# A change to a kernel

A Trainium2 kernel in raw Bass. Each change is traced through the code before it is run; then its result is given, and at the end why.

## The inputs

From the reference program:

~~~python
D_MODEL = 1024
BATCH = 1
SEQ = 256
DEPTH = 2
CHUNK = 64
SSM_WIDTH = D_MODEL // 4
SSM_GROUP = 16
SSM_GROUPS = SSM_WIDTH // SSM_GROUP
SSM_STATE = 64
GMLP_WIDTH = D_MODEL // 4
GMLP_HEADS = 4
GMLP_HEAD_DIM = GMLP_WIDTH // GMLP_HEADS
GMLP_WINDOW = 128
DIFF_WIDTH = D_MODEL // 2
DIFF_HEADS = 4
DIFF_VDIM = DIFF_WIDTH // DIFF_HEADS
DIFF_QK_DIM = DIFF_VDIM // 2
MIX_WIDTH = SSM_WIDTH + GMLP_WIDTH + DIFF_WIDTH
IN_COLS = SSM_WIDTH + 2 * GMLP_WIDTH + 3 * DIFF_WIDTH
D_FF = ((8 * D_MODEL // 3 + 127) // 128) * 128
CONV_WIDTH = 3
ROPE_THETA = 10000.0
Q_BLOCK = 128
EPS = 1e-6
DEPTH_2 = 1
HEAD_DIM = 64
BRANCH_WIDTH = D_MODEL // 2
A_GROUPS = ((128, 1), (512, 4), (2048, 16))
A_HEADS = BRANCH_WIDTH // HEAD_DIM
B_HEADS = BRANCH_WIDTH // HEAD_DIM
B_KV_HEADS = B_HEADS // 4
M_HEADS = 4
M_HEAD_DIM = BRANCH_WIDTH // M_HEADS
N_MEM = 256
GRID_W = 64
NORM_EPS = 1e-6
NEG_INF = -1e30
N_BRANCHES = 3
A_QKV = 3 * len(A_GROUPS) * A_HEADS * HEAD_DIM
def setup_inputs(seed=0):
    out = dict(first_inputs(seed))
    for name, value in second_inputs(seed + 1).items():
        if name != "x":
            out[name + "_2"] = value
    return out
def setup_inputs(seed=0):
    import zlib
    import numpy as np
    out = dict(_drawn_inputs(seed))
    spreads = {}
    factors = {'ssm_a_re': 64.0,
     'ssm_a_im': 22.256,
     'ssm_log_dt': 25.032,
     'ssm_b_re': 30.064,
     'ssm_b_im': 31.32,
     'ssm_c_re': 30.632,
     'ssm_c_im': 32.224,
     'ssm_b_glu': 46.296,
     'gmlp_v_g': 5.421,
     'gmlp_b_s': 4.666,
     'q_norm_g': 4.05,
     'k_norm_g': 4.53,
     'lambda_k1': 8.0,
     'subln_g': 3.681,
     'ffn_norm_g': 2.832,
     'b_merge_2': 14.395,
     'q_norm_2': 40.289,
     'k_norm_2': 58.074,
     'g_mem_2': 22.798,
     'conv_b': 2.998,
     'g_pre_2': 3.488,
     'w_br_a_2': 8.0,
     'g_post_2': 8.0}
    for name, (base, spread) in spreads.items():
        noise = np.random.default_rng([zlib.crc32(name.encode()), seed]).standard_normal(out[name].shape)
        drawn = base * np.exp(spread * noise) if base else spread * noise
        out[name] = __import__('jax').numpy.asarray(drawn.astype(out[name].dtype))
    for name, factor in factors.items():
        out[name] = (out[name] * factor).astype(out[name].dtype)
    return out
~~~

## The kernel

This version passes the check below. Parts that the changes do not touch are left out, as marked.

~~~python
from contextlib import ExitStack
import math
import numpy as np
import concourse.bass as bass
from concourse import mybir
P = 128
TOK, TT = 256, 2
D, KD = 1024, 8
LAYERS = 2
GROUPS, GCH, STATE = 16, 16, 64
ST = GROUPS * STATE // P
QKD, VD, DH = 64, 128, 4
FF = 2816
FT = FF // P
UNITS = FT // 2
HD, AH, NG, BH, MH, MD = 64, 8, 3, 8, 4, 128
# ... lines 17 to 19 left out
RAW, RING = 5, 5
# ... lines 21 to 23 left out
CHUNKS = [("km", 8, 512), ("vm", 8, 512)]
for _l in range(LAYERS):
    CHUNKS += [(f"ssm_u{_l}", 8, 256), (f"q{_l}", 8, 512), (f"k{_l}", 8, 512), (f"v{_l}", 8, 512),
# ... lines 27 to 33 stand in the diff
NAMES = [c[0] for c in CHUNKS]
# ... lines 35 to 40 stand in the diff
    c = chunk(name)
    return FIRST[c] + PAIRS[c]
BRANCH_ORDER = [b + str(n) for n in range(2) for b in "abm"]
A_CHUNKS = [f"a{w}{g}" for w in "qkv" for g in range(NG)] + ["ga"]
SILU_ORDER = ["gb", "gm", "ga"]
EMPTIED = {"km": [("mem_ev", 2)], "vm": [("mem_ev", 4)], "mq": [("mq_ev", 2)], "bq": [("bqn_ready", 2)],
# ... lines 47 to 60 left out
    EMPTIED[A_CHUNKS[_n]] = [("rot_terms", 4 * _n + 4)]
# ... lines 62 to 65 left out
    EMPTIED[SILU_ORDER[_n]] = [("silu_ready", 2 * _n + 2)]
BUF = []
for _n in NAMES:
    BUF.append(1 - BUF[-1] if BUF else 0)
def buf(name):
    return BUF[chunk(name)]
# ... lines 72 to 83 left out
def build(nc, weights, x, mem, cols, rows, lams, bmerge, consts, amask, bexp, cexp, wst, wglu, out, upto=99):
    with ExitStack() as ctx:
        def sbt(stack, name, shape, dt=F32):
            return stack.enter_context(nc.sbuf_tensor(name, shape, dt))
        sems = {}
        def sem(name):
            if name not in sems:
                sems[name] = ctx.enter_context(nc.semaphore(name))
            return sems[name]
        raw = sbt(ctx, "raw", [P, RAW, 1024])
        whi = sbt(ctx, "whi", [P, RING, 1024], F32R)
        wlo = sbt(ctx, "wlo", [P, RING, 1024], F32R)
        xres = sbt(ctx, "xres", [P, TT, D])
        xn = sbt(ctx, "xn", [P, TT, D])
        xth = sbt(ctx, "xth", [P, KD, TOK], F32R)
        xtl = sbt(ctx, "xtl", [P, KD, TOK], F32R)
# ... lines 100 to 104 left out
        ssq = sbt(ctx, "ssq", [P, 8, 4])
        ssm1 = sbt(ctx, "ssm1", [P, 8, 2])
        rstd = sbt(ctx, "rstd", [P, 8, 2])
# ... lines 108 to 126 left out
        ident = cs("ident")
# ... lines 128 to 165 left out
        hth = sbt(ffs, "hth", [P, FT, TOK], F32R)
        htl = sbt(ffs, "htl", [P, FT, TOK], F32R)
# ... lines 168 to 173 left out
        sm2 = sbt(two, "sm2", [P, 2, NG * TOK])
        pT2 = sbt(two, "pT2", [P, 2, 2 * NG, P])
        rt = sbt(two, "rt", [P, TT, 512])
        brow = rt
        gat = sbt(two, "gat", [P, 3, TT, 512])
# ... lines 179 to 185 left out
        bv = sbt(bm, "bv", [P, TT, P])
# ... lines 187 to 199 left out
        PJ = [ctx.enter_context(nc.psum_tensor(f"PJ{i}", [P, TT, 512], F32)) for i in range(2)]
        S0, S1, T0, T1 = (ctx.enter_context(nc.psum_tensor(n, [P, 512], F32)) for n in ("S0", "S1", "T0", "T1"))
# ... lines 202 to 204 left out
        hi_ready, lo_ready, pair_used = sem("hi_ready"), sem("lo_ready"), sem("pair_used")
# ... lines 206 to 263 left out
        def _(sp):
# ... lines 265 to 298 left out
                            sp.wait_ge(sem("silu_ready"), 6)
# ... lines 300 to 314 left out
        def post_rotate(eng, l, s, products):
            mine = [x for x in range(ST) if (x in POOL_POST) == (s in POOL_POST)]
            name = "state_ready_pool" if s in POOL_POST else "state_ready"
            before = len(mine) * l + mine.index(s)
# ... lines 319 to 323 left out
            eng.wait_ge(sem(name + "_p"), 2 * before + 2)
            eng.tensor_tensor(bu[:, s, 0, :], products[:, 0, 0, :], products[:, 1, 1, :], ALU.subtract).then_inc(sem(name), 1)
            eng.tensor_tensor(bu[:, s, 1, :], products[:, 0, 1, :], products[:, 1, 0, :], ALU.add).then_inc(sem(name), 1)
        DB = [(0, (0, 1, 2, 3)), (1, (0, 1)), (1, (2, 3))]
        DBANKS = [(S0, S1), (T0, T1), (S0, S1)]
        EXPS = [8, 12, 16]
        BM = [("b", h, t) for h in range(BH) for t in range(TT)] + [("m", h, t) for h in range(MH) for t in range(TT)]
        F2, F3 = FIRST[chunk("aq0")], FIRST[chunk("mg0")]
        def bm_slots(n):
            return [k for k in range(len(BM) + 2) if 1 + 3 * k // 2 == n]
        def a_slots(n):
# ... lines 335 to 364 stand in the diff
                before = [i for i in range(c) if BUF[i] == BUF[c]]
                per = 1024 // cw
                for j in (range(PAIRS[c]) if pairs is None else pairs):
                    if j == 0 and before:
                        for s, n in EMPTIED[NAMES[before[-1]]]:
# ... lines 370 to 376 stand in the diff
                    pe.wait_ge(sem("cst_landed"), 16)
                if n >= 1:
# ... lines 379 to 391 left out
                    pe.wait_ge(sem("mix_lo"), 4 * (l + 1))
# ... lines 393 to 396 left out
            for l in range(LAYERS):
# ... lines 398 to 426 left out
                def scores(b):
                    t, heads = DB[b]
                    n = P * (t + 1)
                    if b == 2:
                        pe.wait_ge(sem("da_exp"), 16 * l + EXPS[0])
# ... lines 432 to 438 left out
                def prob_transposes(b):
                    pe.wait_ge(sem("da_w"), 3 * l + b + 1)
                    if b == 2:
                        pe.wait_ge(sem("da_pt"), 3 * l + 1)
                    for i in range(4):
                        m = pe.transpose(PJ[buf(f"v{l}")][:, b % 2, i * P:(i + 1) * P], sm[:, b % 2, 1, i * P:(i + 1) * P], ident)
                    m.then_inc(sem("da_tr"), 1)
                def values(b):
                    t, heads = DB[b]
                    pe.wait_ge(sem("da_pt"), 3 * l + b + 1)
                    for i, h in enumerate(heads):
                        for k in range(t + 1):
                            m = pe.matmul(PJ[buf(f"gmlp{l}")][:, t, h * VD:(h + 1) * VD], pT[:, b % 2, i * (t + 1) + k, :],
                                          v_sb[:, k, h * VD:(h + 1) * VD], start=(k == 0), stop=(k == t), skip_group_check=True)
                    m.then_inc(sem("da_pv"), 1)
# ... lines 454 to 459 left out
                project(f"gmlp{l}", pairs=[2, 3])
                scores(2)
                prob_transposes(0)
                for s, n in EMPTIED[f"gmlp{l}"]:
                    pe.wait_ge(sem(s), n)
# ... lines 465 to 479 stand in the diff
                        s = 4 * ct + j
                        mine = [x for x in range(ST) if (x in POOL_POST) == (s in POOL_POST)]
                        pe.wait_ge(sem("state_ready_pool" if s in POOL_POST else "state_ready"), 2 * (len(mine) * l + mine.index(s) + 1))
                        for c in range(2):
# ... lines 484 to 494 stand in the diff
                        bank = (S1, T0)[f // 2]
# ... lines 496 to 524 stand in the diff
                for t in range(TT):
# ... lines 526 to 537 stand in the diff
                    pe.wait_ge(sem("bm_exp"), k)
                if br == "b":
                    a, b = (h % 2) * HD, (h % 2 + 1) * HD
                    m = pe.matmul(S0[:, 0:TOK], bqT[a:b, h // 2, t * P:(t + 1) * P], bkT[a:b, h // 4, :], start=True, stop=True)
# ... lines 542 to 561 left out
            pe.wait_ge(sem("bv_ready"), 2)
# ... lines 563 to 638 left out
            for nm in BRANCH_ORDER:
                b = "bma".index(nm[0])
                project("br" + nm, xh=oth[:, 4 * b:4 * b + 4, :], xl=otl[:, 4 * b:4 * b + 4, :],
                        ready=(sem("o_lo"), 2 * b, 1))
# ... lines 643 to 654 left out
        def _(act):
            at = [0]
            def hi_upto(n):
                while at[0] < min(n, stop_pair):
                    p = at[0]
                    act.wait_ge(raw_landed[p % RAW], 16 * (p // RAW + 1))
                    if p >= RING:
                        act.wait_ge(pair_used, p - RING + 1)
                    act.activation(whi[:, p % RING, :], raw[:, p % RAW, :], ACT.Copy).then_inc(hi_ready, 1)
                    at[0] += 1
            stop_pair = FIRST[chunk("mq")] if upto == 1 else NPAIRS
            n_sq = [0]
            def squares(n, src, t, half):
                if n_sq[0]:
                    act.wait_ge(sem("ssq_ready"), n_sq[0])
                n_sq[0] += 1
                act.activation(sqs[:, :], src[:, t, half * 512:(half + 1) * 512], ACT.Square,
                               accum_out=ssq[:, n, 2 * t + half:2 * t + half + 1]).then_inc(sem("ssq_ready"), 1)
# ... lines 673 to 706 left out
            for l in range(LAYERS):
# ... lines 708 to 743 left out
                act.wait_ge(sem("ssq_ready"), n_sq[0])
# ... lines 745 to 749 left out
                def exps(b):
                    t, heads = DB[b]
# ... lines 752 to 759 left out
                                           accum_out=st_[:, b, 4 + c, i:i + 1]).then_inc(sem("da_exp"), 1)
# ... lines 761 to 780 left out
                act.wait_ge(sem("mix_tr"), 2 * l + 1)
                act.wait_ge(pair_used, end_pair(f"gmlp{l}"))
                act.copy(xth[:, 2:4, :], S0[:, :]).then_inc(sem("mix_hi"), 1)
                act.wait_ge(sem("mix_tr"), 2 * l + 2)
                act.copy(xth[:, 4:6, :], S1[:, :]).then_inc(sem("mix_hi"), 1)
                act.copy(xth[:, 6:8, :], T0[:, :]).then_inc(sem("mix_hi"), 1)
                act.wait_ge(sem("glu_done"), l + 1)
                for f in range(2):
                    act.activation(md[:, 1, f, :], S0[:, f * TOK:(f + 1) * TOK], ACT.Tanh, scale=0.5,
                                   bias=hb[:, 2 * l + f:2 * l + f + 1]).then_inc(sem("tanh_ready"), 1)
                act.wait_ge(sem("glu_prod"), l + 1)
# ... lines 792 to 801 stand in the diff
                    c = chunk(f"up{l}_{j}")
                    act.wait_ge(pair_used, FIRST[c] + PAIRS[c])
                    if UNITS * l + j >= 2:
                        act.wait_ge(sem("gated"), UNITS * l + j - 1)
# ... lines 806 to 809 left out
                def unit_gelu(j):
                    act.wait_ge(sem("conv_d"), 4 * (UNITS * l + j + 1))
                    act.activation(acc[:, j % 2, 0:2, :], acc[:, j % 2, 0:2, :], ACT.Gelu_apprx_tanh).then_inc(sem("ffn_gelu"), 1)
                def unit_hi(j):
                    act.wait_ge(sem("gated"), UNITS * l + j + 1)
                    act.copy(hth[:, 2 * j:2 * j + 2, :], gtd[:, j % 2, :, :]).then_inc(sem("ht_hi"), 1)
                for j in range(UNITS + 1):
# ... lines 817 to 820 left out
                    if j > 0:
                        unit_hi(j - 1)
                        if j < UNITS:
                            hi_upto(end_pair(f"up{l}_{j}") + 5)
                    if j < UNITS:
# ... lines 826 to 854 stand in the diff
                if i == 1:
# ... lines 856 to 871 stand in the diff
                    hi_upto(F2 + n + 3)
                    if j == 1 and c >= 7:
                        g = c - 7
                        act.wait_ge(pair_used, end_pair(f"av{g}"))
                        for t in range(TT):
                            act.copy(va[:, g, t, :], PJ[buf(f"av{g}")][:, t, :]).then_inc(sem("av_ready"), 1)
                    if 1 <= c <= 6 and j >= 2:
# ... lines 879 to 881 left out
                        act.copy(aqT[:, w, g, 2 * (j - 2):2 * (j - 2) + 2, :], S1[:, :]).then_inc(sem("a_ev"), 1)
# ... lines 883 to 887 left out
                                act.wait_ge(sem("silu_ready"), 4)
# ... lines 889 to 925 left out
            for i in range(2):
# ... lines 927 to 929 left out
                for t in range(TT):
                    act.wait_ge(sem("ssq_ready"), n_sq[0])
                    n_sq[0] += 1
                    act.activation(sqs[:, :], PJ[buf(nm)][:, t, :], ACT.Square,
                                   accum_out=ssq[:, 6, 2 * t + i:2 * t + i + 1]).then_inc(sem("ssq_ready"), 1)
        @block.gpsimd
        def _(pool):
# ... lines 937 to 939 left out
            def link(ins):
                steps[0] += 1
                ins.then_inc(sem("pool_chain"), 1)
                pool.wait_ge(sem("pool_chain"), steps[0])
            def power(out_, in_, n, width, signal):
# ... lines 945 to 953 stand in the diff
                if ST * l + s:
                    pool.wait_ge(sem("pre_rot"), 2 * (ST * l + s))
# ... lines 956 to 962 left out
                pool.tensor_tensor(bu[:, s, 0, :], mp[:, 0, 0, :], mp[:, 1, 1, :], ALU.add).then_inc(sem("pre_rot"), 1)
# ... lines 964 to 994 left out
                        pool.wait_ge(sem("ht_lo"), UNITS * l + j - 1)
# ... lines 996 to 1039 left out
        def _(dve):
# ... lines 1041 to 1043 left out
            def link(ins):
                steps[0] += 1
                ins.then_inc(sem("dve_chain"), 1)
                dve.wait_ge(sem("dve_chain"), steps[0])
            def lo_upto(n):
                while at[0] < min(n, stop_pair):
                    p = at[0]
                    dve.wait_ge(hi_ready, p + 1)
                    dve.tensor_tensor(wlo[:, p % RING, :], raw[:, p % RAW, :], whi[:, p % RING, :].bitcast(F32),
# ... lines 1053 to 1060 stand in the diff
                for f in range(KD):
                    dve.wait_ge(sem("xt_hi"), KD * n + f // 2 * 2 + 2)
                    dve.scalar_tensor_tensor(out=xtl[:, f, :], in0=AUX[f // 2][:, (f % 2) * TOK:(f % 2 + 1) * TOK],
                                             scalar=col(g, o + f, 1), in1=xth[:, f, :].bitcast(F32),
# ... lines 1065 to 1131 left out
            for l in range(LAYERS):
# ... lines 1133 to 1158 left out
                            m.then_inc(sem("dve_chain"), 1)
                            dve.wait_ge(sem("dve_chain"), steps[0])
# ... lines 1161 to 1173 left out
                        dve.tensor_tensor(t2, q8, sg, ALU.mult).then_inc(sem("dve_chain"), 1)
                        dve.tensor_tensor(q8, q8, cg, ALU.mult).then_inc(sem("dve_chain"), 1)
                        steps[0] += 2
                        dve.wait_ge(sem("dve_chain"), steps[0])
                        dve.tensor_tensor(o8[:, :, 0:32], q8[:, :, 0:32], t2[:, :, 32:64], ALU.subtract).then_inc(sem("rope_ready"), 1)
                        dve.tensor_tensor(o8[:, :, 32:64], q8[:, :, 32:64], t2[:, :, 0:32], ALU.add).then_inc(sem("rope_ready"), 1)
                def ssm_scan(s):
                    dve.wait_ge(sem("pre_rot"), 2 * (ST * l + s + 1))
                    r = sp_[:, 3, 8 * l + s:8 * l + s + 1].to_broadcast([P, TOK])
                    for c in range(2):
                        dve.tensor_tensor_scan(bu[:, s, c, :], r, bu[:, s, c, :], 0.0, ALU.mult, ALU.add).then_inc(sem("scanned"), 1)
                    if s in POOL_POST:
                        return
                    dve.wait_ge(sem("scanned"), 2 * (ST * l + s + 1))
                    post_rotate(dve, l, s, md[:, 1:3, :, :])
                def batch_max(b):
                    t, heads = DB[b]
# ... lines 1191 to 1195 left out
                def combine(b):
                    k = len(DB[b][1])
                    dve.wait_ge(sem("da_exp"), 16 * l + EXPS[b])
                    link(dve.reciprocal(st_[:, b, 6:8, 0:k], st_[:, b, 4:6, 0:k]))
                    link(dve.scalar_tensor_tensor(out=st_[:, b, 7, 0:k], in0=st_[:, b, 7, 0:k], scalar=nlam[:, l:l + 1],
                                                  in1=st_[:, b, 4, 0:k], op0=ALU.mult, op1=ALU.mult))
                    p1 = sm[:, b % 2, 1, :].rearrange("p (h n) -> p h n", h=k)
                    link(dve.tensor_tensor(p1, p1, wide(st_[:, b, 7, 0:k], 512 // k, 2), ALU.mult))
                    dve.tensor_tensor(sm[:, b % 2, 1, :], sm[:, b % 2, 1, :], sm[:, b % 2, 0, :], ALU.add).then_inc(sem("da_w"), 1)
                def out_scale(t):
                    dve.wait_ge(sem("da_pv"), 3 * l + (1 if t == 0 else 3))
                    for b in ((0,) if t == 0 else (1, 2)):
                        k = len(DB[b][1])
                        a = DB[b][1][0] * VD
                        o = xn[:, t, a:a + k * VD].rearrange("p (h n) -> p h n", h=k)
                        i = PJ[buf(f"gmlp{l}")][:, t, a:a + k * VD].rearrange("p (h n) -> p h n", h=k)
                        m = dve.tensor_tensor(o, i, wide(st_[:, b, 6, 0:k], VD, 2), ALU.mult)
                        if b == 1:
                            link(m)
                    m.then_inc(sem("da_o"), 1)
# ... lines 1216 to 1228 left out
                combine(0)
                c = chunk(f"gmlp{l}")
                dve.wait_ge(sem("gr_ready"), l + 1)
                dve.wait_ge(sem("qk_tr"), 2 * (l + 1))
                for t in range(TT):
# ... lines 1234 to 1254 stand in the diff
                                             in1=T1[:, f * TOK:(f + 1) * TOK], op0=ALU.mult, op1=ALU.add).then_inc(sem("ypre_ready"), 1)
                dve.wait_ge(sem("osq_ready"), 2 * (l + 1))
                dve.wait_ge(sem("hr_ready"), 2 * (l + 1))
                dve.tensor_reduce(hss[:, 0:8], hsq[:, :, :].rearrange("p t (g d) -> p (t g) d", g=4), AX.X, ALU.add)\
                   .then_inc(sem("oss_ready"), 1)
                dve.wait_ge(sem("mix_tr"), 2 * l + 1)
                dve.wait_ge(sem("mix_hi"), 4 * l + 1)
                dve.tensor_tensor(xtl[:, 2:4, :], S0[:, :].rearrange("p (f d) -> p f d", f=2), xth[:, 2:4, :].bitcast(F32),
                                  ALU.subtract).then_inc(sem("mix_lo"), 1)
# ... lines 1264 to 1270 left out
                for i, bank in enumerate((S1, T0)):
                    dve.tensor_tensor(xtl[:, 4 + 2 * i:6 + 2 * i, :], bank[:, :].rearrange("p (f d) -> p f d", f=2),
                                      xth[:, 4 + 2 * i:6 + 2 * i, :].bitcast(F32), ALU.subtract).then_inc(sem("mix_lo"), 1)
                dve.wait_ge(sem("tanh_ready"), 2 * (l + 1))
                dve.scalar_tensor_tensor(out=md[:, 2, :, :], in0=md[:, 1, :, :], scalar=1.0, in1=md[:, 0, :, :],
                                         op0=ALU.add, op1=ALU.mult).then_inc(sem("glu_prod"), 1)
                dve.wait_ge(sem("mix_hi"), 4 * (l + 1))
                dve.scalar_tensor_tensor(out=xtl[:, 0:2, :], in0=md[:, 2, :, :], scalar=0.5, in1=xth[:, 0:2, :].bitcast(F32),
                                         op0=ALU.mult, op1=ALU.subtract).then_inc(sem("mix_lo"), 1)
# ... lines 1280 to 1291 stand in the diff
                    c = chunk(f"up{l}_{j}")
                    n0 = 4 * (UNITS * l + j)
                    for tap, sh in ((1, 1), (0, 2)):
                        for i in range(4):
# ... lines 1296 to 1300 left out
                            dve.scalar_tensor_tensor(
# ... lines 1302 to 1304 left out
                                op0=ALU.mult, op1=ALU.add).then_inc(sem("conv_m" if tap == 1 else "conv_d"), 1)
                def unit_lo(j):
                    dve.wait_ge(sem("ht_hi"), UNITS * l + j + 1)
                    dve.tensor_tensor(htl[:, 2 * j:2 * j + 2, :], gtd[:, j % 2, :, :], hth[:, 2 * j:2 * j + 2, :].bitcast(F32),
                                      ALU.subtract).then_inc(sem("ht_lo"), 1)
                for j in range(UNITS + 1):
                    if j < UNITS:
                        lo_upto(end_pair(f"up{l}_{j}") + 3)
                        unit_taps(j)
# ... lines 1314 to 1331 stand in the diff
                    m = dve.tensor_reduce(hss[:, heads * t:heads * t + heads], squares_(t).rearrange("p (g d) -> p g d", g=heads),
                                          AX.X, ALU.add)
# ... lines 1334 to 1339 stand in the diff
                    g8 = source(t).rearrange("p (g d) -> p g d", g=heads)
                    x8 = temp(t, 0).rearrange("p (g d) -> p g d", g=heads)
                    dve.tensor_tensor(x8, g8, wide(hr[:, which, heads * t:heads * t + heads], HD, 2), ALU.mult).then_inc(sem(sems_[0]), 1)
                dve.wait_ge(sem(sems_[0]), 2)
                for t in range(TT):
                    x8 = temp(t, 0).rearrange("p (g d) -> p g d", g=heads)
                    t8 = temp(t, 1).rearrange("p (g d) -> p g d", g=heads)
                    link(dve.tensor_tensor(t8, x8, wide(tabq[:, 2 * which + 1, t, :], heads), ALU.mult))
                    link(dve.tensor_tensor(x8, x8, wide(tabq[:, 2 * which, t, :], heads), ALU.mult))
                    x16 = temp(t, 0).rearrange("p (g d) -> p g d", g=2 * heads)
                    t16 = temp(t, 1).rearrange("p (g d) -> p g d", g=2 * heads)
                    for o in outs(t, x16, t16):
                        o16, xx, tt_ = o
                        dve.tensor_tensor(o16[:, :, 0:16], xx[:, :, 0:16], tt_[:, :, 16:32], ALU.subtract).then_inc(sem(sems_[1]), 1)
                        dve.tensor_tensor(o16[:, :, 16:32], xx[:, :, 16:32], tt_[:, :, 0:16], ALU.add).then_inc(sem(sems_[1]), 1)
# ... lines 1355 to 1362 stand in the diff
                    for c in range(2):
# ... lines 1364 to 1382 stand in the diff
                dve.wait_ge(pair_used, end_pair(nm))
                if c:
# ... lines 1385 to 1460 left out
            for i, b in enumerate(BRANCH_ORDER):
# ... lines 1462 to 1467 left out
                for t in range(TT):
                    g = gt[:, t, at_:at_ + 512]
                    o = merged[:, t, 512 * n:512 * n + 512] if b[0] == "a" else g
                    dve.scalar_tensor_tensor(out=o, in0=g, scalar=1.0, in1=PJ[buf(nm)][:, t, :],
                                             op0=ALU.add, op1=ALU.mult).then_inc(sem("y_gated"), 1)
            for i in range(4):
                dve.wait_ge(sem("m_hi"), i + 1)
                dve.scalar_tensor_tensor(out=xtl[:, 2 * i:2 * i + 2, :], in0=AUX[i][:, :].rearrange("p (f n) -> p f n", f=2),
                                         scalar=0.5, in1=xth[:, 2 * i:2 * i + 2, :].bitcast(F32),
                                         op0=ALU.mult, op1=ALU.subtract).then_inc(sem("m_lo"), 1)
            for i in range(2):
                nm = f"wo{i}"
                lo_upto(end_pair(nm) + 1)
# ... lines 1481 to 1487 stand in the diff
                link(dve.scalar_tensor_tensor(out=xn[:, t, :], in0=xn[:, t, :], scalar=rstd[:, 6, t:t + 1], in1=gpost[:, :],
                                              op0=ALU.mult, op1=ALU.mult))
                dve.tensor_tensor(xn[:, t, :], xn[:, t, :], xres[:, t, :], ALU.add).then_inc(sem("y_ready"), 1)
# ... lines 1491 to 1509 left out
    return np.concatenate(parts, axis=1).astype(np.float32)
# ... lines 1511 to 1514 left out
    return np.where(np.concatenate(parts, axis=1), 0.0, NEG).astype(np.float32)
def layout(i):
    def cut(w, n):
        return w.reshape(w.shape[0] // P, P, w.shape[1])
    tiles = {}
    for l in range(LAYERS):
        w = i["w_in"][l]
        at = 0
        for nm, n in (("ssm_u", 256), ("gmlp", 512), ("q", 512), ("k", 512), ("v", 512)):
# ... lines 1524 to 1530 stand in the diff
            tiles[f"up{l}_{j}"] = np.concatenate([up[:, 256 * j:256 * j + 256], up[:, FF + 256 * j:FF + 256 * j + 256]], 1)
    w = i["w_in_2"][0]
    at = 0
    for nm, n in [(f"a{c}{g}", 512) for c in "qkv" for g in range(NG)] + \
            [("bq", 512), ("bkv", 256), ("mq", 512), ("ga", 512), ("gb", 512), ("gm", 512)] + [(f"mg{j}", 512) for j in range(6)]:
        tiles[nm] = w[:, at:at + n]
# ... lines 1537 to 1543 left out
    for (nm, k, n), first, pairs in zip(CHUNKS, FIRST, PAIRS):
        per = 1024 // n
# ... lines 1546 to 1592 left out
~~~

## The check

Each version is built for the chip and then run in the instruction-level simulator with its race detector on. The run must end, and the outputs must be finite and agree with the reference within bounds. A version can fail by a data race, a semaphore race, a deadlock, NaN or inf, wrong values, a read of memory that it has not written, or a refusal by the build. The simulator fills memory that was never written with NaN and refuses most reads of bytes that still belong to an earlier tile.

## Change 1, to the kernel above

~~~diff
--- before.py
+++ after.py
@@ -27,7 +27,7 @@
                (f"gmlp{_l}", 8, 512), (f"out{_l}_0", 8, 512), (f"out{_l}_1", 8, 512)]
     CHUNKS += [(f"up{_l}_{j}", 8, 512) for j in range(UNITS)]
     CHUNKS += [(f"down{_l}_0", FT, 512), (f"down{_l}_1", FT, 512)]
-CHUNKS += [("mq", 8, 512), ("bq", 8, 512), ("bkv", 8, 256), ("gb", 8, 512), ("gm", 8, 512)]
+CHUNKS += [("mq", 8, 512), ("bq", 8, 512), ("gb", 8, 512), ("bkv", 8, 256), ("gm", 8, 512)]
 CHUNKS += [(f"a{w}{g}", 8, 512) for w in "qkv" for g in range(NG)] + [("ga", 8, 512)]
 CHUNKS += [(f"mg{i}", 8, 512) for i in range(6)]
 CHUNKS += [(f"br{b}{n}", 4, 512) for n in range(2) for b in "abm"] + [("wo0", 8, 512), ("wo1", 8, 512)]
@@ -35,6 +35,7 @@
 PAIRS = [k * n // 1024 for _, k, n in CHUNKS]
 FIRST = [sum(PAIRS[:i]) for i in range(len(CHUNKS))]
 NPAIRS = sum(PAIRS)
+OUT_PAIRS = (1, 2, 3, 0)
 def chunk(name):
     return NAMES.index(name)
 def end_pair(name):
@@ -335,30 +336,52 @@
             return [k for k in range(AH * TT + 2) if 4 * k // 3 == n]
         @block.tensor
         def _(pe):
-            def pair_products(p, kt0, banks, fm, xh, xl, cw, last_k):
+            def last_pairs(name, j0, ks, xh, xl):
+                c = chunk(name)
+                for t in range(TT):
+                    for j in range(j0, PAIRS[c]):
+                        p = FIRST[c] + j
+                        if t == 0:
+                            pe.wait_ge(hi_ready, p + 1)
+                            pe.wait_ge(lo_ready, p + 1)
+                        for kk in range(2):
+                            k = 2 * ks[j] + kk
+                            wh, wl = (w[:, p % RING, kk * 512:(kk + 1) * 512] for w in (whi, wlo))
+                            o = PJ[BUF[c]][:, t, :]
+                            h, lw = xh[:, k, t * P:(t + 1) * P], xl[:, k, t * P:(t + 1) * P]
+                            last = j == PAIRS[c] - 1 and kk == 1
+                            pe.matmul(o, h, wh, start=(j == 0 and kk == 0), stop=False, skip_group_check=True)
+                            pe.matmul(o, h, wl, start=False, stop=False, skip_group_check=True)
+                            m = pe.matmul(o, lw, wh, start=False, stop=last, skip_group_check=True)
+                        if t == 1:
+                            m.then_inc(pair_used, 1)
+                    if t == 0:
+                        m.then_inc(sem("tile0_done"), 1)
+            def pair_products(p, kt0, banks, fm, xh, xl, cw, is_first, is_last):
                 r = p % RING
                 n_k = 1024 // cw
                 pe.wait_ge(hi_ready, p + 1)
                 pe.wait_ge(lo_ready, p + 1)
                 for kk in range(n_k):
                     k = kt0 + kk
+                    first, last = is_first and kk == 0, is_last and kk == n_k - 1
                     wh, wl = whi[:, r, kk * cw:(kk + 1) * cw], wlo[:, r, kk * cw:(kk + 1) * cw]
                     if fm:
                         for f in range(cw // P):
                             o = banks[f // 2][:, (f % 2) * TOK:(f % 2 + 1) * TOK]
                             a, b = wh[:, f * P:(f + 1) * P], wl[:, f * P:(f + 1) * P]
-                            pe.matmul(o, a, xh[:, k, :], start=(k == 0 and f % 2 == 0), stop=False, skip_group_check=True)
+                            pe.matmul(o, a, xh[:, k, :], start=(first and f % 2 == 0), stop=False, skip_group_check=True)
                             pe.matmul(o, a, xl[:, k, :], start=False, stop=False, skip_group_check=True)
-                            m = pe.matmul(o, b, xh[:, k, :], start=False, stop=(k == last_k), skip_group_check=True)
+                            m = pe.matmul(o, b, xh[:, k, :], start=False, stop=last, skip_group_check=True)
                     else:
                         for t in range(TT):
                             o = banks[t][:, 0:cw]
                             h, lw = xh[:, k, t * P:(t + 1) * P], xl[:, k, t * P:(t + 1) * P]
-                            pe.matmul(o, h, wh, start=(k == 0), stop=False, skip_group_check=True)
+                            pe.matmul(o, h, wh, start=first, stop=False, skip_group_check=True)
                             pe.matmul(o, h, wl, start=False, stop=False, skip_group_check=True)
-                            m = pe.matmul(o, lw, wh, start=False, stop=(k == last_k), skip_group_check=True)
+                            m = pe.matmul(o, lw, wh, start=False, stop=last, skip_group_check=True)
                 return m
-            def project(name, fm=False, xh=xth, xl=xtl, ready=None, pairs=None):
+            def project(name, fm=False, xh=xth, xl=xtl, ready=None, pairs=None, order=None):
                 c = chunk(name)
                 _, n_k, cw = CHUNKS[c]
                 banks = [PJ[BUF[c]][:, 0, :], PJ[BUF[c]][:, 1, :]]
@@ -370,7 +393,8 @@
                             pe.wait_ge(sem(s), n)
                     if ready:
                         pe.wait_ge(ready[0], ready[1] + (j + 1) * ready[2])
-                    m = pair_products(FIRST[c] + j, j * per, banks, fm, xh, xl, cw, n_k - 1)
+                    m = pair_products(FIRST[c] + j, (order[j] if order else j) * per, banks, fm, xh, xl, cw,
+                                      j == 0, j == PAIRS[c] - 1)
                     m.then_inc(pair_used, 1)
             def norm_transposes(n):
                 if n == 0:
@@ -465,15 +489,21 @@
                 values(0)
                 prob_transposes(1)
                 values(1)
-                prob_transposes(2)
-                values(2)
                 pe.wait_ge(sem("vn_ready"), 2 * (l + 1))
                 pe.wait_ge(sem("wst_ready"), l + 1)
-                pe.wait_ge(sem("da_exp"), 16 * (l + 1))
+                pe.wait_ge(sem("da_exp"), 16 * l + EXPS[1])
                 for h in range(4):
                     m = pe.matmul(T0[:, h * P:(h + 1) * P], wsts[:, h, :], md_vn(h), start=(h == 0), stop=True,
                                   skip_group_check=True)
                 m.then_inc(sem("sgu_done"), 1)
+                prob_transposes(2)
+                values(2)
+                pe.wait_ge(sem("da_exp"), 16 * (l + 1))
+                pe.wait_ge(sem("sgu_ready"), 4 * (l + 1))
+                for f in range(2):
+                    for t in range(TT):
+                        m = pe.transpose(S0[:, f * TOK + t * P:f * TOK + (t + 1) * P], xn[:, t, 512 + f * P:512 + (f + 1) * P], ident)
+                m.then_inc(sem("mix_tr"), 1)
                 pe.wait_ge(sem("cex_ready"), 2 * (l + 1))
                 for ct in range(2):
                     for j in range(4):
@@ -484,11 +514,6 @@
                             m = pe.matmul(T1[32 * j:32 * j + 32, ct * TOK:(ct + 1) * TOK], cex[:, c, s, :], bu[:, s, c, :],
                                           start=(c == 0), stop=(c == 1), skip_group_check=True)
                 m.then_inc(sem("y_done"), 1)
-                pe.wait_ge(sem("sgu_ready"), 4 * (l + 1))
-                for f in range(2):
-                    for t in range(TT):
-                        m = pe.transpose(S0[:, f * TOK + t * P:f * TOK + (t + 1) * P], xn[:, t, 512 + f * P:512 + (f + 1) * P], ident)
-                m.then_inc(sem("mix_tr"), 1)
                 pe.wait_ge(sem("diff_ready"), 2 * (l + 1))
                 for f in range(4):
                     for t in range(TT):
@@ -496,29 +521,33 @@
                         m = pe.transpose(bank[:, (f % 2) * TOK + t * P:(f % 2) * TOK + (t + 1) * P],
                                          xn[:, t, f * P:(f + 1) * P], ident)
                 m.then_inc(sem("mix_tr"), 1)
+                out = dict(ready=(sem("mix_lo"), 4 * l, 1), order=OUT_PAIRS)
+                project(f"out{l}_0", pairs=[0], **out)
                 pe.wait_ge(sem("wglu_landed"), 16 * (l + 1))
                 pe.wait_ge(sem("gelu_ready"), 2 * (l + 1))
-                pe.wait_ge(sem("mix_lo"), 4 * l + 1)
                 for f in range(2):
                     for k in range(2):
                         m = pe.matmul(S0[:, f * TOK:(f + 1) * TOK], wglus[:, k, f * P:(f + 1) * P], md_g(k),
                                       start=(f == 0 and k == 0), stop=(k == 1), skip_group_check=True)
                 m.then_inc(sem("glu_done"), 1)
-                pe.wait_ge(sem("mix_lo"), 4 * (l + 1))
-                project(f"out{l}_0")
-                project(f"out{l}_1")
+                project(f"out{l}_0", pairs=[1, 2, 3], **out)
+                before = [i for i in range(chunk(f"out{l}_1")) if BUF[i] == buf(f"out{l}_1")][-1]
+                for s, n in EMPTIED[NAMES[before]]:
+                    pe.wait_ge(sem(s), n)
+                last_pairs(f"out{l}_1", 0, OUT_PAIRS, xth, xtl)
                 norm_transposes(2 + 2 * l)
                 xt = (sem("xt_lo"), 8 * (2 + 2 * l), 2)
                 for j in range(UNITS):
                     project(f"up{l}_{j}", fm=True, ready=xt)
                 for i in range(2):
-                    project(f"down{l}_{i}", xh=hth, xl=htl, ready=None if i else (sem("ht_lo"), UNITS * l, 1))
+                    project(f"down{l}_{i}", xh=hth, xl=htl, ready=None if i else (sem("ht_lo"), UNITS * l, 1),
+                            pairs=range(FT // 2 - 4 * i))
+                last_pairs(f"down{l}_1", FT // 2 - 4, range(FT // 2), hth, htl)
             if upto == 1:
                 return
             norm_transposes(5)
             project("mq", fm=True, ready=(sem("xt_lo"), 40, 2))
             project("bq")
-            project("bkv")
             project("gb")
             pe.wait_ge(sem("brope_ready"), 4)
             for f in range(4):
@@ -526,12 +555,13 @@
                     m = pe.transpose((T0, T1)[f // 2][:, (f % 2) * TOK + t * P:(f % 2) * TOK + (t + 1) * P],
                                      rt[:, t, f * P:(f + 1) * P], ident)
             m.then_inc(sem("b_tr"), 1)
-            pe.wait_ge(sem("bkrope_ready"), 8)
+            project("bkv")
+            project("gm")
+            pe.wait_ge(sem("bkrope_ready"), 16)
             for f in range(2):
                 for t in range(TT):
                     m = pe.transpose(S0[:, f * TOK + t * P:f * TOK + (t + 1) * P], xn[:, t, 256 + f * P:256 + (f + 1) * P], ident)
             m.then_inc(sem("b_tr"), 1)
-            project("gm")
             def bm_scores(k):
                 br, h, t = BM[k]
                 if k:
@@ -792,10 +822,11 @@
                 act.activation(xth[:, 0:2, :], md[:, 2, :, :], ACT.Copy, scale=0.5).then_inc(sem("mix_hi"), 1)
                 for i in range(2):
                     nm = f"out{l}_{i}"
-                    hi_upto(end_pair(nm) + (1 if i == 0 else RING))
+                    hi_upto(end_pair(nm) + (4 if i == 0 else 1))
                     for t in range(TT):
                         act.wait_ge(sem("resid"), 8 * l + 2 * i + t + 1)
                         squares(2 + 2 * l, xres, t, i)
+                hi_upto(end_pair(nm) + 3)
                 act.wait_ge(pair_used, end_pair(f"out{l}_1"))
                 norm_hi(2 + 2 * l)
                 def unit_first(j):
@@ -826,29 +857,25 @@
                         unit_gelu(j)
                 for i in range(2):
                     nm = f"down{l}_{i}"
-                    hi_upto(end_pair(nm) + (1 if i == 0 else RING))
+                    hi_upto(end_pair(nm) + (4 if i == 0 else 1))
                     for t in range(TT):
                         if l == LAYERS - 1 and upto == 1:
                             continue
                         act.wait_ge(sem("resid"), 8 * l + 4 + 2 * i + t + 1)
                         squares(3 + 2 * l, xres, t, i)
+                hi_upto(end_pair(nm) + 3)
             if upto == 1:
                 return
             act.wait_ge(pair_used, FIRST[chunk("mq")])
             norm_hi(5)
-            hi_upto(end_pair("mq") + 1)
+            hi_upto(end_pair("mq") + 4)
             act.wait_ge(pair_used, end_pair("mq"))
             for t in range(TT):
                 act.copy(mqT[:, 2 * t:2 * t + 2, :], PJ[buf("mq")][:, t, :]).then_inc(sem("mq_ev"), 1)
-            hi_upto(end_pair("bq") + 1)
+            hi_upto(end_pair("bq") + 4)
             act.wait_ge(pair_used, end_pair("bq"))
             for t in range(TT):
                 act.activation(sm2[:, t, 0:512], PJ[buf("bq")][:, t, :], ACT.Square).then_inc(sem("bsq_ready"), 1)
-            hi_upto(end_pair("bkv") + 1)
-            act.wait_ge(pair_used, end_pair("bkv"))
-            for t in range(TT):
-                act.activation(pT2[:, t, 0, :], PJ[buf("bkv")][:, t, 0:P], ACT.Square).then_inc(sem("bksq_ready"), 1)
-                act.copy(bv[:, t, :], PJ[buf("bkv")][:, t, P:2 * P]).then_inc(sem("bv_ready"), 1)
             def gate_tanh(nm, th):
                 i = SILU_ORDER.index(nm)
                 act.wait_ge(pair_used, end_pair(nm))
@@ -856,16 +883,21 @@
                     act.wait_ge(sem("silu_ready"), 2)
                 for t in range(TT):
                     act.activation(th[:, t, 0:512], PJ[buf(nm)][:, t, :], ACT.Tanh, scale=0.5).then_inc(sem("th_ready"), 1)
-            hi_upto(end_pair("gb") + 2)
+            hi_upto(end_pair("gb") + 3)
             act.wait_ge(sem("bhss_ready"), 1)
             gate_tanh("gb", sm2)
             act.wait_ge(sem("b_tr"), 1)
             act.copy(bqT[:, 0:2, :], T0[:, :]).then_inc(sem("b_ev"), 1)
             act.copy(bqT[:, 2:4, :], T1[:, :]).then_inc(sem("b_ev"), 1)
+            hi_upto(end_pair("bkv") + 4)
+            act.wait_ge(pair_used, end_pair("bkv"))
+            for t in range(TT):
+                act.activation(pT2[:, t, 0, :], PJ[buf("bkv")][:, t, 0:P], ACT.Square).then_inc(sem("bksq_ready"), 1)
+                act.copy(bv[:, t, :], PJ[buf("bkv")][:, t, P:2 * P]).then_inc(sem("bv_ready"), 1)
+            hi_upto(end_pair("gm") + 3)
+            gate_tanh("gm", sm2)
             act.wait_ge(sem("b_tr"), 2)
             act.copy(bkT[:, :, :], S0[:, :]).then_inc(sem("b_ev"), 1)
-            hi_upto(end_pair("gm") + 2)
-            gate_tanh("gm", sm2)
             for c, nm in enumerate(A_CHUNKS):
                 for j in range(4):
                     n = 4 * c + j
@@ -945,9 +977,10 @@
                 link(pool.tensor_scalar(out_, in_, 1.0 / width, EPS, ALU.mult, ALU.add))
                 pool.tensor_tensor(out_, out_, mhalf[:, 0:n], ALU.pow).then_inc(sem(signal), 1)
             def norm_rstd(n):
-                pool.wait_ge(sem("ssq_ready"), 4 * (n + 1))
-                link(pool.tensor_tensor(ssm1[:, n, :], ssq[:, n, 0:4:2], ssq[:, n, 1:4:2], ALU.add))
-                power(rstd[:, n, :], ssm1[:, n, :], 2, D, "rstd_ready")
+                for t in range(TT):
+                    pool.wait_ge(sem("ssq_ready"), 4 * n + (2 if n < 2 else 3) if t == 0 else 4 * n + 4)
+                    link(pool.tensor_tensor(ssm1[:, n, t:t + 1], ssq[:, n, 2 * t:2 * t + 1], ssq[:, n, 2 * t + 1:2 * t + 2], ALU.add))
+                    power(rstd[:, n, t:t + 1], ssm1[:, n, t:t + 1], 1, D, "rstd_ready")
             HR_AFTER = ((0, 3), (3, 5))
             def pre_rotate(l, s):
                 pool.wait_ge(sem("bu_ready"), ST * l + s + 1)
@@ -1053,8 +1086,8 @@
                                       ALU.subtract).then_inc(lo_ready, 1)
                     at[0] += 1
             def norm_scale(n, src):
-                dve.wait_ge(sem("rstd_ready"), n + 1)
-                for t in range(TT):
+                for t in range(TT):
+                    dve.wait_ge(sem("rstd_ready"), 2 * n + t + 1)
                     dve.tensor_scalar(xn[:, t, :], src[:, t, :], rstd[:, n, t:t + 1], None, ALU.mult).then_inc(sem("xn_ready"), 1)
             def norm_lo(n):
                 g, o = NORM_GAIN[n]
@@ -1234,21 +1267,21 @@
                     dve.scalar_tensor_tensor(out=xn[:, t, 768:1024], in0=PJ[BUF[c]][:, t, 256:512], scalar=gr[:, l, t:t + 1],
                                              in1=row("vg", 256 * l, 256), op0=ALU.mult, op1=ALU.mult).then_inc(sem("vn_ready"), 1)
                     dve.tensor_copy(ug[:, t, :], PJ[BUF[c]][:, t, 0:256]).then_inc(sem("ug_ready"), 1)
-                ssm_scan(5)
                 combine(1)
                 batch_max(2)
+                ssm_scan(5)
                 out_scale(0)
-                combine(2)
-                ssm_scan(6)
-                out_scale(1)
-                ssm_scan(7)
-                lo_upto(end_pair(f"gmlp{l}") + RING)
                 dve.wait_ge(sem("sgu_done"), l + 1)
                 for h in range(4):
                     dve.scalar_tensor_tensor(out=xn[:, :, 512 + h * 64:576 + h * 64],
                                              in0=T0[:, h * P:(h + 1) * P].rearrange("p (t d) -> p t d", t=TT),
                                              scalar=col("bs", 4 * l + h, 1), in1=ug[:, :, h * 64:(h + 1) * 64],
                                              op0=ALU.add, op1=ALU.mult).then_inc(sem("sgu_ready"), 1)
+                combine(2)
+                ssm_scan(6)
+                ssm_scan(7)
+                out_scale(1)
+                lo_upto(end_pair(f"gmlp{l}") + RING)
                 dve.wait_ge(sem("y_done"), l + 1)
                 for f in range(2):
                     dve.scalar_tensor_tensor(out=md[:, 1, f, :], in0=uT[:, f, :], scalar=col("dskip", 2 * l + f, 1),
@@ -1280,12 +1313,15 @@
                 def residual(nm, i, ahead):
                     c = chunk(nm)
                     lo_upto(end_pair(nm) + ahead)
-                    dve.wait_ge(pair_used, FIRST[c] + PAIRS[c])
                     for t in range(TT):
+                        if i == 1 and t == 0:
+                            dve.wait_ge(sem("tile0_done"), 2 * l + (2 if nm[0] == "d" else 1))
+                        else:
+                            dve.wait_ge(pair_used, FIRST[c] + PAIRS[c])
                         dve.tensor_tensor(xres[:, t, 512 * i:512 * i + 512], PJ[BUF[c]][:, t, :],
                                           xres[:, t, 512 * i:512 * i + 512], ALU.add).then_inc(sem("resid"), 1)
-                residual(f"out{l}_0", 0, 1)
-                residual(f"out{l}_1", 1, RING)
+                residual(f"out{l}_0", 0, 4)
+                residual(f"out{l}_1", 1, 1)
                 norm_scale(2 + 2 * l, xres)
                 norm_lo(2 + 2 * l)
                 def unit_taps(j):
@@ -1314,18 +1350,18 @@
                         lo_upto(end_pair(f"up{l}_{j}") + 4)
                     if j > 0:
                         unit_lo(j - 1)
-                residual(f"down{l}_0", 0, 1)
-                residual(f"down{l}_1", 1, RING)
+                residual(f"down{l}_0", 0, 4)
+                residual(f"down{l}_1", 1, 1)
             if upto == 1:
                 return
             norm_scale(5, xres)
             norm_lo(5)
-            lo_upto(end_pair("mq") + 1)
+            lo_upto(end_pair("mq") + 2)
             aco, asi = (cs(z).rearrange("p (t d) -> p t d", t=TT) for z in ("acos", "asin"))
             for i, (g, tb) in enumerate((("qn2", aco), ("qn2", asi), ("kn2", aco), ("kn2", asi))):
                 dve.tensor_tensor(tabq[:, i, :, :], tb, wide(row(g), TT), ALU.mult).then_inc(sem("tabq_ready"), 1)
-            lo_upto(end_pair("bq") + 1)
-            def head_norm_rope(heads, squares_, source, sq_sem, n_sq, which, temp, outs, sems_):
+            lo_upto(end_pair("bq") + 3)
+            def head_norm_rope(heads, squares_, source, sq_sem, n_sq, which, temp, outs, sems_, lo_ahead):
                 w = heads * HD
                 dve.wait_ge(sem(sq_sem), n_sq)
                 for t in range(TT):
@@ -1334,6 +1370,7 @@
                     if t == 0:
                         link(m)
                 m.then_inc(sem("bhss_ready"), 1)
+                lo_upto(lo_ahead)
                 dve.wait_ge(sem("bhr_ready"), which + 1)
                 dve.wait_ge(sem("tabq_ready"), 4)
                 for t in range(TT):
@@ -1355,8 +1392,7 @@
             head_norm_rope(BH, lambda t: sm2[:, t, 0:512], lambda t: PJ[buf("bq")][:, t, :], "bsq_ready", 2, 0,
                            lambda t, i: xn[:, t, 512 * i:512 * i + 512],
                            lambda t, x, z: [(rt[:, t, :].rearrange("p (g d) -> p g d", g=16), x, z)],
-                           ("bqn_ready", "brope_ready"))
-            lo_upto(end_pair("bkv") + 1)
+                           ("bqn_ready", "brope_ready"), end_pair("bq") + RING)
             def twice(t, x, z):
                 out_ = []
                 for h in range(2):
@@ -1364,19 +1400,20 @@
                         a = 256 + P * h + HD * c
                         out_.append((xn[:, t, a:a + HD].rearrange("p (g d) -> p g d", g=2), x[:, 2 * h:2 * h + 2, :], z[:, 2 * h:2 * h + 2, :]))
                 return out_
+            def silu(nm, th):
+                i = SILU_ORDER.index(nm)
+                for t in range(TT):
+                    dve.wait_ge(sem("th_ready"), 2 * i + t + 1)
+                    dve.scalar_tensor_tensor(out=gat[:, i, t, :], in0=th[:, t, 0:512], scalar=1.0, in1=PJ[buf(nm)][:, t, :],
+                                             op0=ALU.add, op1=ALU.mult).then_inc(sem("silu_ready"), 1)
+            lo_upto(end_pair("gb") + 3)
+            silu("gb", sm2)
+            lo_upto(end_pair("bkv") + 3)
             dve.wait_ge(sem("brope_ready"), 4)
             dve.wait_ge(sem("bv_ready"), 2)
             head_norm_rope(2, lambda t: pT2[:, t, 0, :], lambda t: PJ[buf("bkv")][:, t, 0:P], "bksq_ready", 2, 1,
-                           lambda t, i: xn[:, t, P * i:P * i + P], twice, ("bkn_ready", "bkrope_ready"))
-            def silu(nm, th):
-                i = SILU_ORDER.index(nm)
-                for t in range(TT):
-                    dve.wait_ge(sem("th_ready"), 2 * i + t + 1)
-                    dve.scalar_tensor_tensor(out=gat[:, i, t, :], in0=th[:, t, 0:512], scalar=1.0, in1=PJ[buf(nm)][:, t, :],
-                                             op0=ALU.add, op1=ALU.mult).then_inc(sem("silu_ready"), 1)
-            lo_upto(end_pair("gb") + 2)
-            silu("gb", sm2)
-            lo_upto(end_pair("gm") + 2)
+                           lambda t, i: xn[:, t, P * i:P * i + P], twice, ("bkn_ready", "bkrope_ready"), end_pair("bkv") + RING)
+            lo_upto(end_pair("gm") + 3)
             silu("gm", sm2)
             def rot_terms(c):
                 nm = A_CHUNKS[c]
@@ -1481,7 +1518,7 @@
                 dve.wait_ge(sem("ssq_ready"), 4 * 6 + 2 * i + 2)
                 for t in range(TT):
                     dve.tensor_copy(xn[:, t, 512 * i:512 * i + 512], PJ[buf(nm)][:, t, :]).then_inc(sem("wo_ev"), 1)
-            dve.wait_ge(sem("rstd_ready"), 7)
+            dve.wait_ge(sem("rstd_ready"), 14)
             dve.wait_ge(sem("gpost_landed"), 16)
             dve.wait_ge(sem("wo_ev"), 4)
             for t in range(TT):
@@ -1524,7 +1561,8 @@
             tiles[f"{nm}{l}"] = w[:, at:at + n]
             at += n
         for j in range(2):
-            tiles[f"out{l}_{j}"] = i["w_out"][l][:, 512 * j:512 * j + 512]
+            w_out = i["w_out"][l][:, 512 * j:512 * j + 512].reshape(4, D // 4, 512)
+            tiles[f"out{l}_{j}"] = np.concatenate([w_out[k] for k in OUT_PAIRS], 0)
             tiles[f"down{l}_{j}"] = i["w_down"][l][:, 512 * j:512 * j + 512]
         for j in range(UNITS):
             up = i["w_up"][l]
~~~

### Trace

1. The hunks, in order.
- CHUNKS: "gb" moves ahead of "bkv"; FIRST, PAIRS and BUF parity follow.
- OUT_PAIRS = (1, 2, 3, 0).
- PE: `last_pairs` is new (tile 0 first, then tile 1, `tile0_done`); `pair_products` takes is_first/is_last; `project` takes `order`.
- PE layer: SGU matmuls into T0 go before `prob_transposes(2)`; the S0 transposes go before the y matmuls; out0 pair 0 goes before the GLU; out1 and the last four pairs of down1 use `last_pairs`.
- PE second block: bkv after `b_tr` 1, gm before the k transposes, `bkrope_ready` 8 becomes 16.
- ACT: lookaheads, bkv after gb, gm before the bkT copy.
- Pool: `norm_rstd` per tile.
- DVE: `norm_scale`, SGU order, `residual`, `head_norm_rope`, silu order, `rstd_ready` 14.
- Layout: w_out rows permuted.

2. Buffer parity. Order was mq, bq, bkv, gb, gm; now mq, bq, gb, bkv, gm. With mq in x: bq 1-x, gb x, bkv 1-x, gm x. gb and bkv swap PJ buffers; every use goes through `buf(...)`. EMPTIED of the previous chunk in a buffer: gb waits for mq, bkv for bq (`bqn_ready` 2), gm for gb (`silu_ready` 2, SILU_ORDER gb first), aq0 for bkv. EMPTIED["bkv"] is on a left-out line; by name it should concern `bkn_ready` and `bv_ready`, counts unaffected.

3. `bkrope_ready` 16. `twice` returns tuples for h in 2 and c in 2: 4 per tile, each two increments, so 8 per tile and 16 for two. The former wait of 8 could be met with tile 0 alone; 16 is the true total. No hang.

4. Ring counts. Does `last_pairs` hold too many ring slots? RING = 5. out1 has 4 pairs, first p0; no `pair_used` comes until t == 1, so all four pairs must be resident: slots p0..p0+3 need `pair_used` ≥ p0+3-5+1 = p0-1. ACT: `hi_upto(end_pair(out0)+4)` reaches p0+4, needing `pair_used` p0-1 for the last of them. out0 has released p0-1 after its third pair; its fourth requires only its own slot, already converted. DVE `lo_upto(end+4)` is the same before the residual. It closes. For down1's tail, 4 pairs: `hi_upto(end_pair(down0)+4)` converts only the first four pairs of down1. The next call is `hi_upto(end_pair(down1)+1)`, at i = 1 after down0's squares; it blocks per pair on `pair_used`. Last pair p=end: needs `pair_used` ≥ end-4, which is the number before the tail plus 0: tail starts at pair end-4, so all before it used = end-4. Met. The following end+1 and end+2 need `pair_used` up to end-2.

5. Does ACT block on something circular at i = 1? `hi_upto(end+1)` converts p = end, needing `pair_used` ≥ end-4 (p-RING+1). Met before the tail. Then squares wait for `resid`, tile 0, which needs `tile0_done`. DVE `lo_upto(end+1)` needs the same. No cycle. `hi_upto(end+3)` afterwards needs `pair_used` end-2, supplied by tile 1 on PE, which waits for nothing new. The DVE `raw` slots are refilled on a left-out SP line.

6. down1 `project` with `pairs=range(FT // 2 - 4 * i)`: FT = 22, so 11 pairs for i = 0 and 0..6 for i = 1. PAIRS = 22*512/1024 = 11; tail j = 7..10, `ks = range(11)`, k = 14..21. Start is `j == 0 and kk == 0`, false in the tail; the bank was started at j = 0. Stop falls on j = 10, kk = 1. In `project`, `is_last` is j == 10, not reached for down1. The accumulation is sound. `tile0_done` counts per layer: out1 gives 2l+1, down1 gives 2l+2; DVE waits `2*l + (2 if "d" else 1)`. Correct.

7. PSUM bank sharing: tile 0 and tile 1 are [P, TT, 512] fp32, one 2 KiB bank each. DVE reads bank 0 while PE writes bank 1; the Trainium skill's bank rule permits different banks. ACT squares read xres.

8. OUT_PAIRS. Layout reshapes to (4, 256, 512) and concatenates blocks 1,2,3,0. Stored pair j therefore holds rows of pair OUT_PAIRS[j]; `kt0 = order[j]*per`, per = 2, so k = 2,3 / 4,5 / 6,7 / 0,1. `mix_lo` order on DVE: xtl[2:4], then [4:6], [6:8], then [0:2]; waits 4l+j+1 match. xth is implied, since each DVE write waits for `mix_hi` first (4l+1 for the first; lines 1264 to 1270 hold the middle). out1 has no `ready` but follows out0 on PE, which waited 4(l+1).

9. out0 pair 0 before the GLU: GLU writes S0 with start; its old `mix_lo` 4l+1 wait covered reads of S0 by ACT and DVE. Now `project(pairs=[0])` waits 4l+1, equal. At j == 0 EMPTIED of the chunk before in the buffer also waits: out0's buffer. Order q,k,v,gmlp,out0,out1: ssm_u x, q 1-x, k x, v 1-x, gmlp x, out0 1-x, out1 x. out0's predecessor is v: PJ of v also holds `prob_transposes`. The readers of batch 2's transposes produce pT before `values(2)`, which waits `da_pt` 3l+3; closed by PE order. out1's predecessor gmlp: EMPTIED["gmlp"] is waited before `values(0)` as well, so may it omit `da_o`, the reads by `out_scale`? `last_pairs` writes PJ[gmlp]; `diff_ready` 2(l+1) was waited on PE before the transposes of xn, which follow `out_scale` in data. Closed.

10. SGU moved. T0 is also the scores bank of b = 1: DBANKS[1] = (T0, T1). The matmul waits `da_exp` 16l+12 = EXPS[1], all batch-1 exps. DVE's `batch_max(1)` read comes before those exps in data. Batch 2 is in S0, S1. T0's earlier reader is thus done. SGU reads md_vn after `vn_ready`; T0 is next written by the diff transposes, f // 2 = 1, after `diff_ready`, issued by a chain behind `out_scale(1)` on DVE, after the four `sgu_ready` ops, and PE itself waits `sgu_ready` 4(l+1). S0 transposes wait `da_exp` 16(l+1). Closed.

11. Order on DVE: `sgu_done` now waited before `combine(2)`, and PE's SGU before `prob_transposes(2)`, which needs `da_w` 3l+3. PE's SGU needs `vn_ready` (earlier on DVE), `wst_ready`, exps 12. PE reaches it after `values(1)`, needing `da_pt` 3l+2 from ACT or DVE. The `da_pt` producer is unseen in 761 to 780 on ACT; exps(2) need `batch_max(2)`, which precedes. `out_scale(0)` needs `values(0)`. No cycle.
Does ug or xn overlap? `out_scale(t)` writes xn[:, t, 0:512], SGU writes xn columns 512:768 and vn sits in 768:1024. Disjoint. The new order of `ssm_scan(5)` after `combine(1)` uses separate tiles; DVE's own post-rotate products share md[:, 1:3], written only by DVE steps and Pool, unchanged in order.
y matmuls still write T1 after `da_exp` 16(l+1).

12. combine(1), then `batch_max(2)`, with `sm[:, b % 2]`: combine(2) writes sm slot 0 after batch 0's transposes, long ordered by `da_exp` of b = 2 through lines left out; unchanged.

13. `norm_rstd` per tile. For n ≥ 2 the squares order is i = 0: t0, t1; i = 1: t0, t1, so tile 0 needs 3 and tile 1 needs 4. For n < 2 the wait is 2, implying t-major order in left-out lines. n = 5: is its ssq count 4n+4 = 24, squares(3 + 2l) with l = 1 is n = 5. Yes. For n = 6, the final squares wo: i = 0 gives t0, t1, then i = 1 t0 third. Column 2t+i matches. `power` increments `rstd_ready` once per tile: 14 for n = 6. `norm_scale` waits 2n+t+1. `power` uses mhalf[:, 0:1], and `ssq_ready` is read by Pool with ≥ on a chain where ACT serialises itself: each square waits the previous count. `link` handles the middle steps. n = 1 and 0 (memory) norms fit if all `norm_scale` orders match.
On xn: for out1, `norm_scale(2+2l)` comes after `residual` has waited for tile 1; it writes xn, whose readers include PE's diff and SGU transposes, done before out1. For down, xn's readers include the norm transposes. `norm_lo` writes xtl after `xt_hi`. Closed.

14. gb/bkv block. sm2: `sm2` squares of bq, read by reduces; gb's tanh waits `bhss_ready` 1. gm's tanh waits `silu_ready` 2 (under `if i == 1`). PE: `bq`, `gb`, then `brope_ready` 4, needing DVE's head_norm with `lo_upto(end_pair("bq")+RING)` inside, after `bhss_ready`. That is gb's four pairs plus one; the fifth, p = end_bq+4, needs hi, i.e. `pair_used` ≥ end_bq: PE has finished bq. hi for p = end_bq+4 is from ACT `hi_upto(end_pair("gb")+3)`, the next ACT call after the bq squares, needing `raw_landed` and `pair_used`. Fine. Next ACT converts gb's end+3 (bkv has 2 pairs, plus gm first): needs `pair_used` end_gb+2-4 = end_gb-2; PE gives it while gb runs, with lo for gb coming from DVE. DVE lo for gb's four pairs is issued before `bhr_ready`. Good.
bkv: DVE `lo_upto(end_gb+3)` needs ACT hi to end_gb+3, issued before ACT's gb tanh. silu gb needs `th_ready`. Then `lo_upto(end_bkv+3)` = end_gb+5: hi p = end_gb+4 needs `pair_used` end_gb, issued by ACT after the `b_ev` copies, which wait `b_tr` 1: satisfied by `brope_ready`. PE bkv needs lo end_gb+2, done, and `bqn_ready`. Next `head_norm_rope` for k: `lo_upto(end_bkv+RING)` needs hi end_bkv+5. ACT: `hi_upto(end_pair("bkv")+4)` only; then bkv squares, then `hi_upto(end_gm+3)` = end_bkv+7, whose p = end_bkv+4 needs `pair_used` ≥ end_bkv; met. Its p = end_bkv+6 needs end_bkv+2, gm pairs with lo up to +5. PE's gm needs `silu_ready` 2: done. No cycle; S0 for k transposes comes after gm, its readers earlier.

15. `xn` in `twice` columns 256+ and temp columns 0..255: q's temp in xn is finished because DVE waits `brope_ready` 4 before the k-head; rt is separate. DVE next writes to xn are in left-out lines; DVE runs ahead by silu gm only, as before modulo PE order. `rot_terms` and rt reuse depend on left-out waits: rt read by `b_tr` 1, now earlier. bm S0 use: `bm_scores` on S0 follows `b_ev` waits in left-out lines. ACT's gm tanh now precedes the bkT copy; `b_ev` order stays 1, 2, 3.

16. Same-engine RAW on DVE: `silu("gb")` reads sm2 and PJ, written by others. The k-head's pT2 read precedes other use. `residual` tile-1 wait unchanged. Riskiest new access: DVE reading bank t = 0 of out1/down1 while PE is in tile 1, closed by `m.then_inc(sem("tile0_done"), 1)` on the last tile-0 matmul. The forecast is that the version passes, the residual doubt lying in left-out counts.

Verdict before the run: it passes the check (chance of passing: 77 in 100).

### Result

The version passed the check.

## Why change 1 passed

A near version failed with a data race:

~~~text
RaceCondition: Single-core race (core 0)
READ(xn) without proper synchronization with prior op WRITE(xn) which is DVE instruction #794, but this READ is only synchronized with DVE instructions through #791.
Prior Instruction I-11540 : DVE TensorTensor wait:S[dve_chain]>=113 out=[dt.float32@xn_set+1280:[[2048, 128], [32, 2], [1, 16]]] in=[dt.float32@xn_set+1024:[[2048, 128], [32, 2], [1, 16]], dt.float32@xn_set+1168:[[2048, 128], [32, 2], [1, 16]]] op=AluOpType.subtract  update:S[bkrope_ready]++1
[cut]
~~~

From that version to this one:

~~~diff
--- before.py
+++ after.py
@@ -558,5 +558,5 @@
             project("bkv")
             project("gm")
-            pe.wait_ge(sem("bkrope_ready"), 8)
+            pe.wait_ge(sem("bkrope_ready"), 16)
             for f in range(2):
                 for t in range(TT):
~~~

The weakest place is the k-head rope feeding PE's transposes of `xn[:, t, 256 + f * P:...]`. `twice` returns four targets per tile and each target increments `bkrope_ready` twice: 8 per tile, 16 for both. `pe.wait_ge(sem("bkrope_ready"), 16)` is therefore the line that orders tile 1.

The near version differs only in waiting for 8. Its message names a DVE subtract writing at offset 1280 = 1024 + 256, the first target of tile 1, instruction #794, while the read is synchronized through #791. That fits: 8 ends tile 0's rope, two `link` multiplies of tile 1 follow, then #794.

The kernel before change 1 also waited for 8 and passed. There DVE had converted only to `end_pair("bkv") + 1` before the k-head, and the rest of gb by `lo_upto(end_pair("gb") + 2)` after it. PE's `project("gb")`, ahead of the transposes, waited on `lo_ready` from those later DVE instructions, which covered tile 1.

Change 1 passes `end_pair("bkv") + RING` into the k-head, so all four gm pairs are converted before the rope and `project("gm")` orders nothing. The deciding rule, that the wait must cover every write read, comes from the message and the code's counts. The chip was not run.

The trace in hindsight. The forecast was right. Step 3 decided it: 8 per tile, 16 in total, so the wait covers tile 1. It did not say that `lo_ready` from later DVE work had made 8 enough before, and step 16 named `tile0_done` as riskiest.

Step 11 is false in "written only by DVE steps and Pool": Pool's products are in `mp`, and `act.activation(md[:, 1, f, :], ...ACT.Tanh` writes `md[:, 1]` as well as DVE.

Steps 9 to 12 and 15 rested partly on left-out lines (`diff_ready`, `batch_max`, `rot_terms`), and step 13 inferred the t-major order for n < 2. The pass settles those doubts for the simulator only.

To carry over. When weight conversions are moved ahead of a producer on the same engine, recount the consumer's semaphore over every tile it reads, since a too-small count may have been covered by the later conversions' semaphore.
